# A change to a kernel

A Trainium2 kernel in raw Bass. Each change is traced through the code before it is run; then its result is given, and at the end why.

## The inputs

From the reference program:

~~~python
D_MODEL = 1024
BATCH = 1
SEQ = 512
DEPTH = 2
DEC_BATCH = 8
DEC_SEQ = 8
PAST_LEN = 2048
PAGE_SIZE = 128
N_MIXERS = 2
N_MLA_LAYERS = (DEPTH + N_MIXERS - 1) // N_MIXERS
N_SSM_LAYERS = DEPTH // N_MIXERS
N_HEADS = 16
D_NOPE = 64
D_ROPE = 32
D_V = 64
Q_LORA = 512
KV_LORA = 256
ROPE_THETA = 10000.0
Q_BLOCK = 128
D_IN_MLA = Q_LORA + KV_LORA + D_ROPE
GROUP_SIZE = 16
N_GROUPS = D_MODEL // GROUP_SIZE
STATE_DIM = 64
DT_MIN = 1e-3
DT_MAX = 1e-1
D_FF = 4 * D_MODEL
EPS = 1e-6
kernel_name = "hybrid_mla_s5_decoder_step"
~~~

The reference program's inputs, by name, type and shape:

~~~text
x_prompt: float32 [1, 512, 1024]
x_sample: float32 [8, 8, 1024]
cache_ckv: float32 [1, 160, 128, 256]
cache_kpe: float32 [1, 160, 128, 32]
state_ssm_re: float32 [1, 8, 64, 64]
state_ssm_im: float32 [1, 8, 64, 64]
page_table: int32 [8, 16]
norm_mix: float32 [2, 1024]
norm_mlp: float32 [2, 1024]
norm_final: float32 [1024]
mla_w_in: float32 [1, 1024, 800]
mla_q_norm: float32 [1, 512]
mla_kv_norm: float32 [1, 256]
mla_w_q_up: float32 [1, 512, 1536]
mla_w_kv_up: float32 [1, 256, 2048]
mla_w_o: float32 [1, 1024, 1024]
ssm_a_re: float32 [1, 64, 64]
ssm_a_im: float32 [1, 64, 64]
ssm_log_dt: float32 [1, 64]
ssm_b_re: float32 [1, 64, 64, 16]
ssm_b_im: float32 [1, 64, 64, 16]
ssm_c_re: float32 [1, 64, 16, 64]
ssm_c_im: float32 [1, 64, 16, 64]
ssm_d: float32 [1, 1024]
ssm_w_glu: float32 [1, 1024, 2048]
mlp_w1: float32 [2, 1024, 4096]
mlp_w2: float32 [2, 4096, 1024]
~~~

## The kernel

This version passes the check below. Parts that the changes do not touch are left out, as marked.

~~~python
from contextlib import ExitStack
import math
import concourse.bass as bass
from concourse import mybir
from concourse.alu_op_type import AluOpType as ALU
F32 = mybir.dt.float32
F32R = mybir.dt.float32r
BF16 = mybir.dt.bfloat16
I32 = mybir.dt.int32
ACT = mybir.ActivationFunctionType
AX = mybir.AxisListType
ds = bass.ds
P = 128
D = 1024
KT = D // P
SEQ, DEC_B, DEC_Q = 512, 8, 8
NS = DEC_B * DEC_Q
N = SEQ + NS
HALF = N // 2
HEADS, NOPE, ROPE, DV = 16, 64, 32, 64
QL_D, KV_D = 512, 256
HD = NOPE + ROPE
SCALE = HD ** -0.5
PAIRS = HEADS // 2
BLK = SEQ // P
PAGES, PAGE = 16, 128
# ... lines 27 to 33 left out
NC = N // T
PC = SEQ // T
SEG = 32
# ... lines 37 to 44 left out
HI, LO = 0, 1
# ... lines 46 to 49 left out
CREDIT = 1
class Tally:
    def __init__(self, sem):
        self.sem, self.n, self.i, self.stride, self.k = sem, 0, None, 0, 0
    def add(self, k=1):
# ... lines 55 to 62 left out
    def enter(self, i, stride):
        self.i, self.stride, self.k = i, stride, 0
    def leave(self, count):
        assert self.k == self.stride, (self.k, self.stride)
        self.n += count * self.stride
        self.i = None
def build(nc, I, O):
    ctx = ExitStack()
    with ctx:
        def sb(name, shape, dt=F32):
            return ctx.enter_context(nc.sbuf_tensor(name, shape, dt))
        def sem(name):
            return ctx.enter_context(nc.semaphore(name))
# ... lines 76 to 80 left out
        side, hR = sb_with_parts("side", [P, 2 * KT * N], [P, KT, 2, N], F32R)
# ... lines 82 to 88 left out
        ropeq = sb("ropeq", [P, N])
        ropek = sb("ropek", [P, N])
# ... lines 91 to 95 left out
        sq = sb("sq", [P, 2, N])
        kpR = sb("kpR", [P, N])
        acc = sb("acc", [P, N])
        rstd = sb("rstd", [P, N])
        tmpa = sb("tmpa", [P, 2, N])
# ... lines 101 to 105 left out
        def view(n):
            offset[0] += n
            assert offset[0] <= 18432, offset[0]
            return arena[:, offset[0] - n:offset[0]]
# ... lines 110 to 114 left out
        ckvT = view(2 * N).rearrange("p (r n) -> p r n", r=2)
        QL = view(2 * 1024).rearrange("p (r n) -> p r n", r=2)
        QPE = view(1024)
        OLT = view(2 * 1024).rearrange("p (r b n) -> p r b n", r=2, b=DEC_B)
        flat_c = view(2048)
        cq_tail = flat_z[:, offset[0] - HALF:offset[0]]
        CN = flat_c.rearrange("p (b n) -> p b n", b=DEC_B)
# ... lines 122 to 136 stand in the diff
        probT = view(2 * SEQ).rearrange("p (a t n) -> p a t n", a=2, t=BLK)
        offset[0] = mark - 1024
        SW = PAST + DEC_Q
        KP3 = cut_view(PAGES * 3 * ROPE).rearrange("p (g z n) -> p g z n", g=PAGES, z=3)
# ... lines 141 to 145 left out
        S = view(2 * SW).rearrange("p (a n) -> p a n", a=2)
# ... lines 147 to 154 left out
        KP0 = wraw[:, 1, :, :].rearrange("p k n -> p (k n)").rearrange("p (g n) -> p g n", n=ROPE)
# ... lines 156 to 181 left out
        view = in_arena
        U = flat_h.rearrange("p (g c) -> p g c", g=GROUPS)
        X = view(SEGS * GP * 2 * SEG).rearrange("p (s q a j) -> p s q a j", s=SEGS, a=2, j=SEG)
# ... lines 185 to 197 left out
        bank01 = ctx.enter_context(nc.psum_tensor("bank01", [P, 2, 512], F32))
        bank23 = ctx.enter_context(nc.psum_tensor("bank23", [P, 2, 512], F32))
        bank45 = ctx.enter_context(nc.psum_tensor("bank45", [P, 2, 512], F32))
        bank67 = ctx.enter_context(nc.psum_tensor("bank67", [P, 2, 512], F32))
# ... lines 202 to 208 stand in the diff
        HDR = nc.dram_tensor("s5_input", (D, T, NC), F32, kind="Internal").ap()
        ones_set = sem("ones_set")
        waited = sem("waited")
        const_in = sem("const_in")
# ... lines 213 to 231 left out
        var_ready = sem("var_ready")
        rstd_ready = sem("rstd_ready")
        h_ready = sem("h_ready")
# ... lines 235 to 238 left out
        pstep = sem("pstep")
# ... lines 240 to 252 stand in the diff
        kp3_hi, kp3_sb, new_hi, new_sb, qh_ready = (sem("kp3_hi"), sem("kp3_sb"), sem("new_hi"), sem("new_sb"),
# ... lines 254 to 263 left out
        y_made, yt_done, yt_sb, ca_made, kd_done, kd_sb = (sem("y_made"), sem("yt_done"), sem("yt_sb"),
                                                           sem("ca_made"), sem("kd_done"), sem("kd_sb"))
# ... lines 266 to 290 left out
        H_CKV, H_MIX1 = 0, 2
# ... lines 292 to 297 left out
        def halves(t):
            return t.rearrange("p (a n) -> p a n", a=2)
# ... lines 300 to 308 left out
        w_qup = I["mla_w_q_up"][0].rearrange("(k p) n -> p k n", p=P)
# ... lines 310 to 316 left out
        def apart(eng):
            eng.sem_inc(waited, 1)
# ... lines 319 to 324 left out
        def physical(eng, i, par, g):
            at = i * (2 * PAGES) + (par * PAGES + g)
# ... lines 327 to 334 stand in the diff
            def load_block(n, src, slot=None):
                slot = n % RAW if slot is None else slot
# ... lines 337 to 344 left out
            for half in range(2):
                cols = slice(half * (D // 2), (half + 1) * (D // 2))
# ... lines 347 to 356 left out
            sp.dma_start(ropek[64:128, :], I["c_ropek"]).then_inc(const_in, 16)
            sp.dma_start(ropeq[64:128, :], I["c_ropeq"]).then_inc(const_in, 16)
# ... lines 359 to 365 stand in the diff
            sp.wait_ge(w_lo, 3)
            c0 = QL_D + KV_D
# ... lines 368 to 381 stand in the diff
                    apart(sp)
                for a in range(2):
                    sp.dma_start(CSD[:, a, ds(c * QC, QC), :],
                                 CA[:, a, :, 1:9, :].rearrange("p q k o -> p q (k o)")).then_inc(cs_out, 16)
                sp.wait_ge(yt_sb, c + 1 + CREDIT)
                if not isinstance(c, int):
                    apart(sp)
                sp.dma_start(BSTD[:, ds(c * QC, QC), :, :], bstc[:, :, :, :]).then_inc(bs_out, 16)
                sp.wait_ge(kd_sb, c + 1 + CREDIT)
                if not isinstance(c, int):
                    apart(sp)
                for r in range(T):
                    s = T - 1 - r
                    sp.dma_start(KD[GS * r:GS * r + GS, ds(c * 8, 8), :].rearrange("i g n -> g i n"),
# ... lines 396 to 404 stand in the diff
                    dst = pages[:, 0, g, :] if isinstance(g, int) else\
# ... lines 406 to 418 stand in the diff
            def load_pages(i, par):
                at = [physical(sp, i, par, g) for g in range(PAGES)]
# ... lines 421 to 499 left out
        def _(pool):
# ... lines 501 to 507 left out
            def rest_of_weights(p):
                pool.wait_ge(wq_hi, p + 1)
                if not isinstance(p, int):
                    apart(pool)
                for h in range(2):
                    for to, at, n in ((0, 0, HD), (96, 80, 16), (112, 64, 16)):
                        pool.tensor_tensor(wqL[:, :, h, to:to + n], wq_raw[h][:, :, at:at + n],
                                           wqH[:, :, h, to:to + n].bitcast(F32), ALU.subtract).then_inc(wq_lo, 1)
# ... lines 516 to 522 left out
            for j, (x, y) in enumerate(((0, 0), (1, 1), (0, 1), (1, 0))):
                pool.tensor_tensor(tw(j), f(x), Bn[:, y, :, :], ALU.mult).then_inc(pstep, 1)
            pool.wait_ge(pstep, 4)
# ... lines 526 to 536 stand in the diff
                        .unsqueeze(3).to_broadcast(shape)
                    tv = lambda j: tp[:, j, 0:QC * n * GS].rearrange("p (z a b) -> p z a b", a=n, b=GS)
                    b = [t.unsqueeze(2).to_broadcast(shape) for t in (b_re, b_im)]
# ... lines 540 to 542 left out
                pool.wait_ge(ca_made, p * 2 + CREDIT)
# ... lines 544 to 557 left out
                apart(pool)
                pool.wait_ge(cs_out, p * 32 + CREDIT)
# ... lines 560 to 573 stand in the diff
                    apart(pool)
# ... lines 575 to 635 left out
        def _(pe):
            for s in (t_done, pv_done, sc_done, dt_done, ov_done, olt_done, uk_done, yt_done, kd_done):
                pe.sem_inc(s, CREDIT)
            def transpose(out, in_, rows=None):
                k = in_.shape[0]
                b = in_.base_partition()
                return pe.transpose(out, in_, ident[b:b + k, b:b + k])
# ... lines 643 to 724 left out
            for m in range(1, 7):
# ... lines 726 to 745 left out
                if m == 6:
                    pe.wait_ge(var_ready, 1)
                    turn_powers()
                pe.wait_ge(tile_free, T_A + max(m - 2, 0))
# ... lines 750 to 765 stand in the diff
                pe.wait_ge(p_sb, p * 8 + (u + 1 + CREDIT))
                for t in range(blk + 1):
                    ins = transpose(bank23[:, u % 2, t * P:(t + 1) * P], probs[u % 3][:, t * P:(t + 1) * P])
# ... lines 769 to 774 stand in the diff
                        ins = pe.matmul(bank45[64 * h:64 * h + 64, 0, blk * P:(blk + 1) * P],
                                        V[:, t, 64 * h:64 * h + 64], probT[:, h, t, :],
                                        start=(t == 0), stop=(t == blk))
# ... lines 778 to 785 stand in the diff
            def chunk_lags(p):
                pe.wait_ge(yt_sb, p + 1 + CREDIT)
                pe.wait_ge(ca_made, p * 2 + 2 + CREDIT)
                pe.wait_ge(bbD_sb, p * 2 + 3)
                for a in range(2):
                    for q in range(QC):
                        ins = pe.matmul(bank7[2 * GS * q:2 * GS * (q + 1), 0:P],
                                        bbD[:, a, q, :],
# ... lines 794 to 867 stand in the diff
                    pe.wait_ge(page_in[par][g // 2], b * 32 + 32 * par)
                if g == 0:
                    if first:
# ... lines 871 to 883 left out
            def group_scores(b, par, g):
                n = DEC_Q if g == 8 else 256
                bank = bank45[:, g % 2, 0:n]
# ... lines 887 to 891 left out
                cols = slice(new, new + DEC_Q) if isinstance(b, int) else ds(new, DEC_Q)
                first = True
                for wp, parts in PASSES:
                    for xp in parts:
                        for r in range(2):
                            rhs = cT[g % 3][:, xp, r, :] if g < 8 else ckvN[:, xp, r, cols]
                            pe.matmul(bank, QLb[:, par, wp, r, :], rhs, start=first, stop=False)
                            first = False
# ... lines 900 to 1143 left out
        def _(act):
            for s in (sig_ready, o_sb, p_exp, sc_sb, dt_a, yt_sb):
                act.sem_inc(s, CREDIT)
            def copy(out, in_, scale=1.0):
                return act.activation(out, in_, ACT.Copy, scale=scale)
# ... lines 1149 to 1190 left out
            def cut_block(n, raw=None, place=None):
                raw = n % RAW if raw is None else raw
                place = n % CUT if place is None else place
                q = n // RAW if isinstance(n, int) else None
                act.wait_ge(w_loaded[raw], loads(n, raw))
                if not (isinstance(n, int) and n < CUT):
# ... lines 1197 to 1203 stand in the diff
                ins.then_inc(wq_hi, 1)
            def cut_tokens(dst, ready, r0):
                for k in range(KT):
                    act.wait_ge(ready, r0 + k + 1 if r0 is not None else 1)
                    act.activation(dst[:, k, HI, :], hT[:, k, :], ACT.Copy).then_inc(h_hi, 1)
# ... lines 1209 to 1219 left out
            for m in range(6):
# ... lines 1221 to 1230 left out
                if m < 2:
                    copy(halves(ckvT[:, m, :]), src).then_inc(tile_free, 1)
                else:
                    act.activation(halves(cqH[:, m - 2, :]), src, ACT.Identity,
                                   scale=vecs[:, V_Q + m - 2:V_Q + m - 1]).then_inc(cq_hi, 1)
                if m < 2:
                    c_turned(m)
# ... lines 1238 to 1244 stand in the diff
                if m == 4:
                    cut_queries_of(0)
# ... lines 1247 to 1254 left out
            def unit_exp(p, u):
                n = (UNITS[u][1] + 1) * P
                act.wait_ge(nm_ready, p * 8 + (u + 1))
                act.activation(score_banks[u % 3][:, 0:n], score_banks[u % 3][:, 0:n], ACT.Exp,
                               bias=stat[:, u % 3:u % 3 + 1],
                               accum_out=stat[:, 3 + u % 3:4 + u % 3]).then_inc(p_exp, 1)
            def unit_turned(p, u):
                blk = UNITS[u][1]
                act.wait_ge(t_done, p * 8 + (u + 1 + CREDIT))
                act.wait_ge(pv_done, p * 8 + (u // 2 * 2 + CREDIT))
                copy(probT[:, u % 2, 0:blk + 1, :].rearrange("p t n -> p (t n)"), bank23[:, u % 2, 0:(blk + 1) * P])\
                    .then_inc(pt_sb, 1)
            def heads_out(p):
                act.wait_ge(pv_done, p * 8 + 8 + CREDIT)
                copy(hT[:, ds(p, 1), 0:SEQ].rearrange("p o n -> p (o n)"), bank45[:, 0, :]).then_inc(o_sb, 2)
# ... lines 1270 to 1302 stand in the diff
                    act.wait_ge(sc_done, ring_free(b, g))
                copy(cT[g % 3][:, HI, :, :].rearrange("p r n -> p (r n)"), bank01[:, g % 2, :]).then_inc(ct_hi, 1)
                if g % 2 == 0:
                    copy(kpT3[0:3 * ROPE, g % 3, :], bank23[0:3 * ROPE, 1, 0:256]).then_inc(kt_a, 1)
            def cut_keys(b, par):
                if isinstance(b, int) and b < 2:
                    act.wait_ge(keys0_in, 16 * 2 * PAGES)
# ... lines 1310 to 1314 left out
            def cut_queries(b, par):
                cols = slice(b * P, (b + 1) * P) if isinstance(b, int) else ds(b * P, P)
# ... lines 1317 to 1348 left out
            def probs_out(b, j):
# ... lines 1350 to 1352 left out
                if j < 4:
                    copy(PT[:, 4 * j:4 * j + 4, :].rearrange("p g n -> p (g n)"), bank6[:, :]).then_inc(dt_a, 1)
# ... lines 1355 to 1360 stand in the diff
                ins = copy(kpeN3[ROPE * z:ROPE * z + ROPE, :], kpR[64:96, SEQ:N])
# ... lines 1362 to 1520 left out
        def _(dve):
# ... lines 1522 to 1524 left out
            def own(ins):
                step.add()
                return ins.then_inc(dstep, 1)
            def settle():
                dve.wait_ge(dstep, step.now())
# ... lines 1530 to 1653 left out
            dve.tensor_scalar(v0e[:, SEQ:N], bank45[:, 1, 0:NS], EPS / D, EPS * EPS, ALU.mult, ALU.add).then_inc(rows_sb, 1)
            add_square(Q_CQ, 0)
            rest_of_latent(0)
            powers(2)
# ... lines 1658 to 1664 stand in the diff
            powers(4)
# ... lines 1666 to 1686 left out
            bank = in_banks[6 % 3]
            own(tt(halves(tmpa[64:96, 0, :]), bank[64:96, :, 0:HALF], halves(ropek[64:96, :]), ALU.mult))
            tt(halves(tmpa[64:96, 1, :]), bank[96:128, :, 0:HALF], halves(ropek[96:128, :]), ALU.mult)\
                .then_inc(tile_free, 1)
            latent_rstd(1, QL_D)
# ... lines 1692 to 1701 stand in the diff
            dve.wait_ge(pw_sb, 1)
            own(dve.tensor_copy(a8[:, 0, :], PW[:, 8, :]))
            own(dve.tensor_copy(a8[:, 1, :], PW[:, 17, :]))
            settle()
# ... lines 1706 to 1760 stand in the diff
                dve.wait_ge(kp3_hi, b + 1)
                tt(KP3[:, :, 2, :], KP[:, par, :, :], KP3[:, :, 0, :].bitcast(F32), ALU.subtract).then_inc(kp3_sb, 1)
            def rest_of_queries(b, par):
                dve.wait_ge(qh_ready, b + 1)
                cols = slice(b * P, (b + 1) * P) if isinstance(b, int) else ds(b * P, P)
# ... lines 1766 to 2088 left out
    arrays, ins, outs = {}, {}, {}
# ... lines 2090 to 2092 left out
        ins[name] = nc.dram_tensor(f"in_{name}", a.shape, mybir.dt.from_np(a.dtype), kind="ExternalInput").ap()
# ... lines 2094 to 2098 left out
~~~

## The check

Each version is built for the chip and then run in the instruction-level simulator with its race detector on. The run must end, and the outputs must be finite and agree with the reference within bounds. A version can fail by a data race, a semaphore race, a deadlock, NaN or inf, wrong values, a read of memory that it has not written, or a refusal by the build. The simulator fills memory that was never written with NaN and refuses most reads of bytes that still belong to an earlier tile.

## Change 1, to the kernel above

~~~diff
--- before.py
+++ after.py
@@ -122,15 +122,17 @@
         Cp = view(2 * GP * GS).rearrange("p (a q i) -> p a q i", a=2, q=GP)
         mark = offset[0]
         cqH = cut_view(4 * N).rearrange("p (r n) -> p r n", r=4)
-        qT = view(2 * N).rearrange("p (h n) -> p h n", h=2)
-        kT = view(2 * SEQ).rearrange("p (h n) -> p h n", h=2)
+        qT = [view(2 * N).rearrange("p (h n) -> p h n", h=2), sq[:, :, :]]
+        kT = [t.rearrange("p (h n) -> p h n", h=2)
+              for t in (view(2 * SEQ), tmpa.rearrange("p a n -> p (a n)")[:, 0:2 * SEQ])]
         V = view(BLK * P).rearrange("p (t n) -> p t n", t=BLK)
         wqH = cut_view(4 * 2 * P).rearrange("p (k h n) -> p k h n", k=4, h=2)
         wqL = wR[:, 1].rearrange("p a k n -> p (a k n)")[:, 0:1024].rearrange("p (k h n) -> p k h n", k=4, h=2)
         wq_raw = [wraw[:, s].rearrange("p k n -> p (k n)")[:, N:N + 4 * HD].rearrange("p (k n) -> p k n", k=4) for s in (0, 3)]
         cq_lo = [[wrawR[:, at + HALF * a:at + HALF * a + HALF] for a in range(2)] for at in (3 * 1024, 0, 2 * 1024, 2 * 1024 + N)]
         cq_lo[3][1] = cq_tail
-        wkv = view(2 * 2 * P).rearrange("p (r c h n) -> p r c h n", r=2, c=2, h=2)
+        wkv = [t.rearrange("p (r c h n) -> p r c h n", r=2, c=2, h=2) for t in (view(2 * 2 * P), side[:, 8704:9216])]
+        swapped_part = ropek[64:96, 0:2 * NS].rearrange("p (h n) -> p h n", h=2)
         ukT = view(4 * P).rearrange("p (a n) -> p a n", a=4)
         probs_area = view(2 * SEQ)
         probs = [probs_area[:, 0:SEQ], probs_area[:, SEQ:2 * SEQ], side[:, 8192:8192 + SEQ]]
@@ -202,7 +204,7 @@
         bank6, bank7 = bank67[:, 0, :], bank67[:, 1, :]
         pair = [bank01, bank23]
         in_banks = [bank01, bank23, bank67]
-        score_banks = [bank01[:, 0, :], bank01[:, 1, :], bank6[:, :]]
+        score_banks = [bank01[:, 0, :], bank01[:, 1, :], bank45[:, 1, :]]
         BSTD = nc.dram_tensor("s5_in_to_state", (P, GP, 2, P), F32, kind="Internal").ap()
         CSD = nc.dram_tensor("s5_state_to_out", (P, 2, GP, P), F32, kind="Internal").ap()
         KD = nc.dram_tensor("s5_in_to_out", (P, GROUPS, P), F32, kind="Internal").ap()
@@ -240,13 +242,13 @@
         dprep = sem("dprep")
         kpe_raw = sem("kpe_raw")
         nat_done, nat_sb = sem("nat_done"), sem("nat_sb")
-        hw_in, wq_hi, wq_lo, cq_hi = sem("hw_in"), sem("wq_hi"), sem("wq_lo"), sem("cq_hi")
-        q_done, qn_sb, qr_sb = sem("q_done"), sem("qn_sb"), sem("qr_sb")
+        hw_in, wq_in, wq_hi, wq_lo, cq_hi = (
+            [sem("hw_in0"), sem("hw_in1")], sem("wq_in"), sem("wq_hi"), sem("wq_lo"), sem("cq_hi"))
+        q_done, qn_sb = sem("q_done"), sem("qn_sb")
         k_done, k_sb, v_done, v_sb = sem("k_done"), sem("k_sb"), sem("v_done"), sem("v_sb")
         uk_done, uk_sb, ql_done, ql_sb = sem("uk_done"), sem("uk_sb"), sem("ql_done"), sem("ql_sb")
         s_done, nm_ready, p_exp, p_sb = sem("s_done"), sem("nm_ready"), sem("p_exp"), sem("p_sb")
         t_done, pt_sb, pv_done, o_sb = sem("t_done"), sem("pt_sb"), sem("pv_done"), sem("o_sb")
-        tab_in = sem("tab_in")
         page_in = [[sem(f"page_in{a}{c}") for c in range(4)] for a in range(2)]
         page0_in, keys0_in = sem("page0_in"), sem("keys0_in")
         keys_in = [sem(f"keys_in{a}") for a in range(2)]
@@ -327,8 +329,12 @@
             return eng.value_load(ptab[0:1, at:at + 1] if isinstance(at, int) else ptab[0:1, ds(at, 1)],
                                   min_val=0, max_val=I["cache_ckv"].shape[1] - 1)
         UNITS = [(h, blk) for blk in range(BLK) for h in range(2)]
-        def before(u, ring):
-            return max(u - ring + 1, 0)
+        def ring_of_units(p, u):
+            if u >= 3:
+                return p * 8 + (u - 2) + CREDIT
+            if isinstance(p, int) and p == 0:
+                return None
+            return p * 8 + ((7, 8, 6)[u] - 8) + CREDIT
         block = ctx.enter_context(nc.Block())
         @block.sync
         def _(sp):
@@ -359,7 +365,7 @@
             sp.dma_start(cmask[:, :], I["c_cmask"]).then_inc(const_in, 16)
             sp.dma_start(nmask[:, :], I["c_nmask"]).then_inc(const_in, 16)
             sp.dma_start(ptab[:, :], I["page_table"].rearrange("a b -> (a b)").rearrange("(o n) -> o n", o=1))\
-                .then_inc(tab_in, 16)
+                .then_inc(const_in, 16)
             for m in (4, 5):
                 load_block(m, col(w_in, 0, IN_COL[m]))
             sp.wait_ge(w_hi, 3)
@@ -368,14 +374,15 @@
             sp.dma_start(wraw[:, 2, :, 64:96], w_in[:, :, c0:c0 + 32]).then_inc(w_loaded[2], 16)
             sp.dma_start(wraw[:, 2, :, 96:112], w_in[:, :, c0 + 16:c0 + 32]).then_inc(w_loaded[2], 16)
             sp.dma_start(wraw[:, 2, :, 112:128], w_in[:, :, c0:c0 + 16]).then_inc(w_loaded[2], 16)
-            def pair_weights(p):
+            def query_weights(p):
                 for h in range(2):
-                    sp.dma_start(wq_raw[h], w_qup[:, :, ds(p * (2 * HD) + h * HD, HD)]).then_inc(hw_in, 16)
+                    sp.dma_start(wq_raw[h], w_qup[:, :, ds(p * (2 * HD) + h * HD, HD)]).then_inc(wq_in, 16)
+            def pair_weights(p, par):
                 for r in range(2):
                     for c in range(2):
-                        sp.dma_start(wkv[:, r, c, :, :],
+                        sp.dma_start(wkv[par][:, r, c, :, :],
                                      w_kvup[:, r, ds(p * (2 * P), 2 * P)].rearrange("p (h c n) -> p c h n", h=2, c=2)
-                                     [:, c]).then_inc(hw_in, 16)
+                                     [:, c]).then_inc(hw_in[par], 16)
             def chunk_out(c):
                 sp.wait_ge(ca_made, c * 2 + 2 + CREDIT)
                 if not isinstance(c, int):
@@ -396,9 +403,11 @@
                                  kdc[:, P - GS * s:2 * P - GS * s]).then_inc(kd_out, 16)
             sp.wait_ge(w_hi, 5)
             sp.wait_ge(w_lo, 5)
-            pair_weights(0)
-            sp.wait_ge(tab_in, 16)
+            query_weights(0)
+            pair_weights(0, 0)
+            sp.wait_ge(const_in, 16 * 5)
             sp.wait_ge(blk_done, B_B)
+            pair_weights(1, 1)
             def first_pages(p):
                 for j in range(2):
                     g = p * 2 + j
@@ -406,13 +415,35 @@
                         pages[:, 0, ds(g, 1), :].rearrange("p o n -> p (o n)")
                     sp.dma_start(dst, I["cache_ckv"][0][ds(physical(sp, 0, 0, g), 1)].rearrange("o p n -> (o p) n"))\
                         .then_inc(page0_in, 16)
-            with sp.Fori(0, PAIRS - 1) as p:
-                sp.wait_ge(uk_done, p + 1 + CREDIT)
+                for j in range(4):
+                    g = p * 4 + j
+                    sp.dma_start(KP0[:, ds(g, 1), :].rearrange("p o n -> p (o n)"),
+                                 I["cache_kpe"][0][ds(physical(sp, 0, 0, g), 1)].rearrange("o p n -> (o p) n"))\
+                        .then_inc(keys0_in, 16)
+            def loads_of_pair(p, par):
+                sp.wait_ge(v_done, p + 1)
                 apart(sp)
-                pair_weights(p + 1)
+                pair_weights(p + 2, par)
+                chunk_out(p - 1)
+                sp.wait_ge(wq_lo, p * 6 + 12)
+                apart(sp)
+                query_weights(p + 2)
                 first_pages(p)
-                chunk_out(p)
-            first_pages(PAIRS - 1)
+            sp.wait_ge(wq_hi, 1)
+            sp.wait_ge(wq_lo, 6)
+            query_weights(1)
+            sp.wait_ge(v_done, 1)
+            pair_weights(2, 0)
+            sp.wait_ge(wq_lo, 12)
+            query_weights(2)
+            first_pages(0)
+            loads_of_pair(1, 1)
+            with sp.Fori(0, PAIRS // 2 - 2) as i:
+                loads_of_pair(i * 2 + 2, 0)
+                loads_of_pair(i * 2 + 3, 1)
+            for p in (PAIRS - 2, PAIRS - 1):
+                chunk_out(p - 1)
+                first_pages(p)
             sp.wait_ge(q_done, 2 * PAIRS)
             for m in (0, 1, 3):
                 load_block(B_B + m, col(w_o, 0, m))
@@ -526,11 +557,11 @@
             pool.tensor_tensor(bb[:, 0], tw(0), tw(1), ALU.subtract).then_inc(bb_made, 1)
             pool.tensor_tensor(bb[:, 1], tw(2), tw(3), ALU.add).then_inc(bb_made, 1)
             pool.wait_ge(bb_made, 2)
-            pool.wait_ge(tab_in, 16)
+            pool.wait_ge(const_in, 16 * 5)
             pool.wait_ge(blk_done, B_B)
-            def chunk_of_pair(p):
-                if not isinstance(p, int):
-                    rest_of_weights(p)
+            def chunk_of_pair(p, last=False):
+                if not last:
+                    rest_of_weights(p + 1)
                 def chunk_product(n, out, b_re, b_im):
                     shape = [P, QC, n, GS]
                     pw = lambda a: PW[:, 9 * a:9 * a + n, ds(p * QC, QC)].rearrange("p k q -> p q k")\
@@ -560,14 +591,10 @@
                 apart(pool)
                 pool.tensor_tensor(CA[:, 0].rearrange("p q k o -> p (q k o)"), t[0], t[1], ALU.add).then_inc(ca_made, 1)
                 pool.tensor_tensor(CA[:, 1].rearrange("p q k o -> p (q k o)"), t[2], t[3], ALU.subtract).then_inc(ca_made, 1)
-                for j in range(4):
-                    g = p * 4 + j
-                    pool.dma_start(KP0[:, ds(g, 1), :].rearrange("p o n -> p (o n)"),
-                                   I["cache_kpe"][0][ds(physical(pool, 0, 0, g), 1)].rearrange("o p n -> (o p) n"))\
-                        .then_inc(keys0_in, 16)
             chunk_of_pair(0)
-            with pool.Fori(1, PAIRS) as p:
+            with pool.Fori(1, PAIRS - 1) as p:
                 chunk_of_pair(p)
+            chunk_of_pair(PAIRS - 1, True)
             def load_keys(i, par):
                 pool.wait_ge(kp3_sb, i * 2 + (par - 1))
                 if not isinstance(i, int):
@@ -750,16 +777,19 @@
                 block_mm(B_A + m, in_banks[m % 3], from_h, True, True)
             pe.wait_ge(pw_sb, 1)
             sum_squares(1, Q_MLP0)
-            pe.wait_ge(const_in, 16 * 4)
+            pe.wait_ge(const_in, 16 * 5)
             pe.wait_ge(tile_free, T_B)
             pe.wait_ge(mask_cut, 2)
-            def unit_scores(p, u):
+            def unit_scores(p, par, u):
                 h, blk = UNITS[u]
-                pe.wait_ge(p_sb, p * 8 + (before(u, 3) + CREDIT))
+                if u < 2:
+                    pe.wait_ge(qn_sb, p * 4 + (2 * u + 2))
+                    pe.wait_ge(k_sb, p * 2 + (u + 1))
+                if ring_of_units(p, u) is not None:
+                    pe.wait_ge(p_sb, ring_of_units(p, u))
                 n = (blk + 1) * P
                 bank = score_banks[u % 3]
-                pe.matmul(bank[:, 0:n], qT[0:HD, h, blk * P:(blk + 1) * P], kT[0:HD, h, 0:n],
-                          start=True, stop=False)
+                pe.matmul(bank[:, 0:n], qT[par][:, h, blk * P:(blk + 1) * P], kT[par][:, h, 0:n], start=True, stop=False)
                 pe.matmul(bank[:, blk * P:n], ident16[:, :], cmask16[:, :], start=False, stop=True).then_inc(s_done, 1)
             def unit_turn(p, u):
                 h, blk = UNITS[u]
@@ -769,6 +799,9 @@
                 ins.then_inc(t_done, 1)
             def pair_values(p, u):
                 blk = UNITS[u][1]
+                if u == 0:
+                    pe.wait_ge(v_sb, p + 1)
+                    pe.wait_ge(o_sb, p * 2 + CREDIT)
                 pe.wait_ge(pt_sb, p * 8 + (u + 2))
                 for t in range(blk + 1):
                     for h in range(2):
@@ -778,8 +811,7 @@
                 ins.then_inc(pv_done, 2)
             def chunk_turn(p):
                 pe.wait_ge(y_made, p * 2 + 2 + CREDIT)
-                pe.wait_ge(ql_sb, p * 4 + 4 + CREDIT)
-                for a, bank in enumerate((bank45[:, 1, :], bank7)):
+                for a, bank in enumerate((bank6, bank7)):
                     for q in range(QC):
                         ins = transpose(bank[:, q * P:(q + 1) * P], Y[:, a, q, :])
                 ins.then_inc(yt_done, 1)
@@ -794,74 +826,111 @@
                                         CA[:, a, q, 0:8, :].rearrange("p k o -> p (k o)"),
                                         start=(a == 0), stop=(a == 1))
                 ins.then_inc(kd_done, 1)
-            def keys_product(p):
-                pe.wait_ge(hw_in, p * 96 + 96)
+            def keys_product(p, par):
+                pe.wait_ge(hw_in[par], (p - par) * 32 + 64)
                 for r in range(2):
-                    ins = pe.matmul(bank6[:, :], wkv[:, r, 0, :, :].rearrange("p h n -> p (h n)"), ckvT[:, r, 0:SEQ],
+                    ins = pe.matmul(bank6[:, :], wkv[par][:, r, 0, :, :].rearrange("p h n -> p (h n)"), ckvT[:, r, 0:SEQ],
                                     start=(r == 0), stop=(r == 1))
                 ins.then_inc(k_done, 1)
-            def pair_of_heads(p, last):
-                pe.wait_ge(hw_in, p * 96 + 96)
+            def query_product(p, h, banks):
                 pe.wait_ge(wq_lo, p * 6 + 6)
-                for h in range(2):
-                    for a in range(2):
-                        cols = slice(a * HALF, (a + 1) * HALF)
-                        for j, (w, x) in enumerate(((wqH, HI), (wqH, LO), (wqL, HI))):
-                            for k in range(4):
-                                ins = pe.matmul(pair[h][:, a, 0:HALF], w[:, k, h, :], cqH[:, k, cols] if x == HI else cq_lo[k][a],
-                                                start=(j == k == 0), stop=(j == 2 and k == 3))
-                    ins.then_inc(q_done, 1)
-                pe.wait_ge(h_ready, H_CKV + 2)
-                pe.wait_ge(var_ready, 2)
-                if isinstance(p, int) and p == 0:
-                    keys_product(p)
-                pe.wait_ge(qn_sb, p * 2 + 1)
-                pe.wait_ge(qr_sb, p * 2 + 1)
-                pe.wait_ge(k_sb, p * 2 + 1)
-                pe.wait_ge(kpe_raw, 1)
-                unit_scores(p, 0)
-                pe.wait_ge(o_sb, p * 2 + CREDIT)
-                pe.wait_ge(yt_sb, p + CREDIT)
+                for a in range(2):
+                    cols = slice(a * HALF, (a + 1) * HALF)
+                    for j, (w, x) in enumerate(((wqH, HI), (wqH, LO), (wqL, HI))):
+                        for k in range(4):
+                            ins = pe.matmul(banks[:, a, 0:HALF], w[:, k, h, :], cqH[:, k, cols] if x == HI else cq_lo[k][a],
+                                            start=(j == k == 0), stop=(j == 2 and k == 3))
+                ins.then_inc(q_done, 1)
+            def values_product(par):
                 for t in range(BLK):
                     for r in range(2):
-                        ins = pe.matmul(bank45[:, 1, t * P:(t + 1) * P], ckvT[:, r, t * P:(t + 1) * P],
-                                        wkv[:, r, 1, :, :].rearrange("p h n -> p (h n)"), start=(r == 0), stop=(r == 1))
+                        ins = pe.matmul(bank7[:, t * P:(t + 1) * P], ckvT[:, r, t * P:(t + 1) * P],
+                                        wkv[par][:, r, 1, :, :].rearrange("p h n -> p (h n)"), start=(r == 0), stop=(r == 1))
                 ins.then_inc(v_done, 1)
+            def turn_up_keys(par, bank):
                 for h in range(2):
                     for r in range(2):
-                        ins = transpose(bank45[0:NOPE, 0, (2 * h + r) * P:(2 * h + r + 1) * P], wkv[:, r, 0, h, :])
+                        ins = transpose(bank[0:NOPE, (2 * h + r) * P:(2 * h + r + 1) * P], wkv[par][:, r, 0, h, :])
                 ins.then_inc(uk_done, 1)
-                pe.wait_ge(qn_sb, p * 2 + 2)
-                pe.wait_ge(qr_sb, p * 2 + 2)
-                pe.wait_ge(k_sb, p * 2 + 2)
-                unit_scores(p, 1)
+            def latent_queries(p, par):
                 pe.wait_ge(uk_sb, p + 1)
-                pe.wait_ge(ql_sb, p * 4 + CREDIT)
-                pe.wait_ge(kd_sb, p + CREDIT)
+                pe.wait_ge(qn_sb, p * 4 + 4)
                 for h in range(2):
                     for r in range(2):
-                        ins = pe.matmul(bank7[:, (2 * h + r) * NS:(2 * h + r + 1) * NS], ukT[0:NOPE, 2 * h + r, :],
-                                        qT[0:NOPE, h, SEQ:N], start=True, stop=True)
+                        ins = pe.matmul(bank6[:, (2 * h + r) * NS:(2 * h + r + 1) * NS], ukT[0:NOPE, 2 * h + r, :],
+                                        qT[par][0:NOPE, h, SEQ:N], start=True, stop=True)
                 ins.then_inc(ql_done, 1)
-                for u in range(8):
-                    if u + 2 < 8:
-                        unit_scores(p, u + 2)
-                    if u == 4:
-                        chunk_turn(p)
-                    if u == 6 and not last:
-                        keys_product(p + 1)
-                    if u == 7:
-                        chunk_lags(p)
-                    unit_turn(p, u)
-                    if u == 2:
-                        pe.wait_ge(v_sb, p + 1)
-                    if u >= 2 and u % 2 == 0:
-                        pair_values(p, u - 2)
+            def pair_of_heads(p, par, first=False, last=False):
+                unit_turn(p, 0)
+                unit_turn(p, 1)
+                unit_scores(p, par, 4)
+                if not first:
+                    pe.wait_ge(v_sb, p + 1)
+                    chunk_lags(p - 1)
+                if not last:
+                    pe.wait_ge(ql_sb, p * 4 + 4 + CREDIT)
+                    keys_product(p + 1, 1 - par)
+                unit_scores(p, par, 5)
+                unit_turn(p, 2)
+                pair_values(p, 0)
+                unit_scores(p, par, 6)
+                unit_turn(p, 3)
+                if not last:
+                    pe.wait_ge(k_sb, p * 2 + 4)
+                    if first:
+                        pe.wait_ge(v_sb, 1)
+                    else:
+                        pe.wait_ge(kd_sb, p + CREDIT)
+                    query_product(p + 1, 0, bank67)
+                unit_scores(p, par, 7)
+                unit_turn(p, 4)
+                pair_values(p, 2)
+                unit_turn(p, 5)
+                if not last:
+                    pe.wait_ge(qn_sb, p * 4 + 6)
+                    query_product(p + 1, 1, bank67)
+                unit_turn(p, 6)
+                pair_values(p, 4)
+                if not last:
+                    if first:
+                        pe.wait_ge(kpe_raw, 2)
+                    unit_scores(p + 1, 1 - par, 0)
+                unit_turn(p, 7)
+                if not last:
+                    unit_scores(p + 1, 1 - par, 1)
+                    pe.wait_ge(qn_sb, p * 4 + 8)
+                else:
+                    pe.wait_ge(ql_sb, 4 * PAIRS + CREDIT)
+                    pe.wait_ge(kd_sb, PAIRS - 1 + CREDIT)
+                chunk_turn(p)
+                if not last:
+                    unit_scores(p + 1, 1 - par, 2)
                 pair_values(p, 6)
-            pair_of_heads(0, False)
-            with pe.Fori(1, PAIRS - 1) as p:
-                pair_of_heads(p, False)
-            pair_of_heads(PAIRS - 1, True)
+                if not last:
+                    pe.wait_ge(yt_sb, p + 1 + CREDIT)
+                    unit_scores(p + 1, 1 - par, 3)
+                    turn_up_keys(1 - par, bank6)
+                    values_product(1 - par)
+                    latent_queries(p + 1, 1 - par)
+            for h in range(2):
+                query_product(0, h, pair[h])
+            pe.wait_ge(h_ready, H_CKV + 2)
+            pe.wait_ge(var_ready, 2)
+            keys_product(0, 0)
+            turn_up_keys(0, bank45[:, 0, :])
+            values_product(0)
+            pe.wait_ge(kpe_raw, 1)
+            for u in range(3):
+                unit_scores(0, 0, u)
+            pe.wait_ge(k_sb, 2)
+            latent_queries(0, 0)
+            unit_scores(0, 0, 3)
+            pair_of_heads(0, 0, first=True)
+            with pe.Fori(0, PAIRS // 2 - 1) as i:
+                pair_of_heads(i * 2 + 1, 1)
+                pair_of_heads(i * 2 + 2, 0)
+            pair_of_heads(PAIRS - 1, 1, last=True)
+            chunk_lags(PAIRS - 1)
             def turn_pages(b, par, g):
                 first = isinstance(b, int) and b == 0
                 if g % 2 == 0 and not first:
@@ -1197,7 +1266,9 @@
                     act.wait_ge(blk_done, n - CUT + 1)
                 act.activation(wR[:, place, HI, :, :], wraw[:, raw, :, :], ACT.Copy).then_inc(w_hi, 1)
             def cut_queries_of(p):
-                act.wait_ge(hw_in, p * 96 + 96)
+                act.wait_ge(wq_in, p * 32 + 32)
+                if not (isinstance(p, int) and p == 0):
+                    act.wait_ge(q_done, p * 2)
                 for h in range(2):
                     for to, at, n in ((0, 0, HD), (96, 80, 16), (112, 64, 16)):
                         ins = act.activation(wqH[:, :, h, to:to + n], wq_raw[h][:, :, at:at + n], ACT.Copy)
@@ -1238,7 +1309,7 @@
                 if m == 2:
                     act.wait_ge(r0_stat, 2)
                     act.activation(stat[:, BLK + 1:2 * BLK + 2], stat[:, BLK + 1:2 * BLK + 2], ACT.Sqrt).then_inc(r0_root, 1)
-                    act.wait_ge(const_in, 16 * 4)
+                    act.wait_ge(const_in, 16 * 5)
                     act.wait_ge(head_in, 16 * 7)
                     copy(ident16[:, :], ident[:, :]).then_inc(mask_cut, 1)
                     copy(cmask16[:, :], cmask[:, :]).then_inc(mask_cut, 1)
@@ -1270,33 +1341,57 @@
             def chunk_turned(p):
                 act.wait_ge(yt_done, p + 1 + CREDIT)
                 act.wait_ge(bs_out, p * 16 + CREDIT)
-                for a, bank in enumerate((bank45[:, 1, :], bank7)):
+                for a, bank in enumerate((bank6, bank7)):
                     ins = copy(bstc[:, :, a, :], bank.rearrange("p (q n) -> p q n", q=QC))
                 ins.then_inc(yt_sb, 1)
+            def chunk_inputs(p):
                 act.wait_ge(kd_done, p + CREDIT)
                 for half in range(2):
                     rows = slice(64 * half, 64 * half + 64)
                     copy(bbD[rows, :, :, GS * half:GS * half + GS], bb[rows, :, ds(p * QC, QC), :]).then_inc(bbD_sb, 1)
-            def pair_of_heads(p, last):
+            def keys_out(p, par):
                 act.wait_ge(k_done, p + 1)
-                copy(kT[0:NOPE, 0, :], bank6[0:NOPE, :]).then_inc(k_sb, 1)
-                copy(kT[0:NOPE, 1, :], bank6[NOPE:P, :]).then_inc(k_sb, 1)
+                for h in range(2):
+                    copy(kT[par][0:NOPE, h, :], bank6[64 * h:64 * h + 64, :]).then_inc(k_sb, 1)
+            def up_keys_out(p, bank):
                 act.wait_ge(uk_done, p + 1 + CREDIT)
-                copy(ukT[0:NOPE, :, :].rearrange("p a n -> p (a n)"), bank45[0:NOPE, 0, :]).then_inc(uk_sb, 1)
-                unit_exp(p, 0)
-                unit_exp(p, 1)
-                for u in range(8):
-                    unit_turned(p, u)
-                    if u + 2 < 8:
-                        unit_exp(p, u + 2)
-                    if u == 1 and not last:
-                        cut_queries_of(p + 1)
-                    if u == 5:
-                        chunk_turned(p)
+                copy(ukT[0:NOPE, :, :].rearrange("p a n -> p (a n)"), bank[0:NOPE, :]).then_inc(uk_sb, 1)
+            def pair_of_heads(p, par, last=False):
+                if not last:
+                    cut_queries_of(p + 1)
+                unit_exp(p, 3)
+                unit_turned(p, 0)
+                unit_turned(p, 1)
+                if not last:
+                    keys_out(p + 1, 1 - par)
+                unit_exp(p, 4)
+                unit_exp(p, 5)
+                unit_turned(p, 2)
+                unit_turned(p, 3)
+                unit_exp(p, 6)
+                unit_turned(p, 4)
+                unit_exp(p, 7)
+                unit_turned(p, 5)
+                chunk_inputs(p)
+                unit_turned(p, 6)
+                unit_turned(p, 7)
+                if not last:
+                    unit_exp(p + 1, 0)
+                chunk_turned(p)
+                if not last:
+                    unit_exp(p + 1, 1)
+                    unit_exp(p + 1, 2)
+                    up_keys_out(p + 1, bank6)
                 heads_out(p)
-            with act.Fori(0, PAIRS - 1) as p:
-                pair_of_heads(p, False)
-            pair_of_heads(PAIRS - 1, True)
+            keys_out(0, 0)
+            up_keys_out(0, bank45[:, 0, :])
+            for u in range(3):
+                unit_exp(0, u)
+            pair_of_heads(0, 0)
+            with act.Fori(0, PAIRS // 2 - 1) as i:
+                pair_of_heads(i * 2 + 1, 1)
+                pair_of_heads(i * 2 + 2, 0)
+            pair_of_heads(PAIRS - 1, 1, last=True)
             def pages_turned(b, par, g):
                 act.wait_ge(ct_done, b * 8 + (g + 1))
                 if not (isinstance(b, int) and b == 0 and g < 3):
@@ -1355,6 +1450,7 @@
                 else:
                     copy(PTN[0:DEC_Q, :], bank6[0:DEC_Q, 0:P]).then_inc(dt_a, 1)
             act.wait_ge(ql_sb, 4 * PAIRS + CREDIT)
+            act.wait_ge(ca_made, 2 * PAIRS + CREDIT)
             cut_keys(0, 0)
             copy(ckvN[:, HI, :, :], ckvT[:, :, SEQ:N])
             for z in range(3):
@@ -1658,7 +1754,7 @@
             cut_rest(5)
             add_square(Q_CQ + 1, 1)
             rest_of_latent(1)
-            dve.wait_ge(const_in, 16 * 4)
+            dve.wait_ge(const_in, 16 * 5)
             dve.wait_ge(rows_done, 2)
             tt(ropek[64:128, 0:SEQ], ropek[64:128, 0:SEQ], bank45[64:128, 0, :], ALU.mult)
             tt(ropek[64:128, SEQ:N], ropek[64:128, SEQ:N], bank45[64:128, 1, 0:NS], ALU.mult).then_inc(rows_sb, 1)
@@ -1692,10 +1788,14 @@
             dve.wait_ge(tile_free, T_B)
             own(tt(kpR[64:96, :], tmpa[64:96, 0, :], tmpa[64:96, 1, :], ALU.add))
             settle()
-            for h in range(2):
-                ins = dve.tensor_copy(kT[64:96, h, :], kpR[64:96, 0:SEQ])
-            ins.then_inc(kpe_raw, 1)
+            def rotary_keys(par):
+                for at in (64, 96):
+                    ins = dve.tensor_copy(kT[par][at:at + ROPE, :, :],
+                                          kpR[64:96, 0:SEQ].unsqueeze(1).to_broadcast([ROPE, 2, SEQ]))
+                ins.then_inc(kpe_raw, 1)
+            rotary_keys(0)
             dve.wait_ge(rstd_ready, 2)
+            own(dve.tensor_scalar(ropeq[0:NOPE, :], rstd[0:NOPE, :], SCALE, None, ALU.mult))
             own(tt(ropeq[64:128, :], ropeq[64:128, :], rstd[64:128, :], ALU.mult))
             own(dve.tensor_reduce(same[:, :], ident.rearrange("p (j o) -> p o j", o=GS), AX.X, ALU.add))
             own(dve.memset(kdc[:, 0:P], 0.0))
@@ -1706,55 +1806,86 @@
             def unit_max(p, u):
                 n = (UNITS[u][1] + 1) * P
                 dve.wait_ge(s_done, p * 8 + (u + 1))
-                dve.wait_ge(p_exp, p * 8 + (before(u, 3) + CREDIT))
+                if ring_of_units(p, u) is not None:
+                    dve.wait_ge(p_exp, ring_of_units(p, u))
                 dve.tensor_reduce(stat[:, u % 3:u % 3 + 1], score_banks[u % 3][:, 0:n], AX.X, ALU.max, negate=True)\
                     .then_inc(nm_ready, 1)
             def unit_scale(p, u):
                 n = (UNITS[u][1] + 1) * P
                 dve.wait_ge(p_exp, p * 8 + (u + 1 + CREDIT))
-                dve.wait_ge(t_done, p * 8 + (before(u, 3) + CREDIT))
+                if ring_of_units(p, u) is not None:
+                    dve.wait_ge(t_done, ring_of_units(p, u))
                 c = u % 3
                 own(dve.reciprocal(stat[:, 32 + c:33 + c], stat[:, 3 + c:4 + c]))
                 settle()
                 dve.tensor_scalar(probs[c][:, 0:n], score_banks[c][:, 0:n], stat[:, 32 + c:33 + c], None, ALU.mult)\
                     .then_inc(p_sb, 1)
-            with dve.Fori(0, PAIRS) as p:
-                step.enter(p, 4 + 8)
+            def queries_out(p, par, h, banks):
+                dve.wait_ge(q_done, p * 2 + (h + 1))
+                tt(halves(qT[par][:, h, :]), banks[:, :, 0:HALF], halves(ropeq[:, :]), ALU.mult).then_inc(qn_sb, 1)
+                tt(swapped_part[:, h, :], banks[96:128, 1, HALF - NS:HALF], ropeq[96:128, SEQ:N], ALU.mult).then_inc(qn_sb, 1)
+            def rotary_rows(p, par):
+                dve.wait_ge(qn_sb, p * 4 + 4)
                 for h in range(2):
-                    dve.wait_ge(q_done, p * 2 + (h + 1))
-                    dve.scalar_tensor_tensor(out=halves(qT[0:NOPE, h, :]), in0=pair[h][0:NOPE, :, 0:HALF], scalar=SCALE,
-                                             in1=halves(rstd[0:NOPE, :]), op0=ALU.mult, op1=ALU.mult).then_inc(qn_sb, 1)
-                    own(tt(halves(tmpa[64:96, 0, :]), pair[h][64:96, :, 0:HALF], halves(ropeq[64:96, :]), ALU.mult))
-                    own(tt(halves(tmpa[64:96, 1, :]), pair[h][96:128, :, 0:HALF], halves(ropeq[96:128, :]), ALU.mult))
-                    settle()
-                    tt(qT[64:96, h, :], tmpa[64:96, 0, :], tmpa[64:96, 1, :], ALU.add).then_inc(qr_sb, 1)
-                    dve.wait_ge(qr_sb, p * 2 + (h + 1))
-                unit_max(p, 0)
+                    tt(QPE[0:ROPE, :].rearrange("p (t h) -> p t h", h=HEADS)[:, :, ds(p * 2 + h, 1)],
+                       qT[par][64:96, h, SEQ:N].unsqueeze(2), swapped_part[:, h, :].unsqueeze(2), ALU.add).then_inc(ql_sb, 1)
+            def latent_queries(p):
+                dve.wait_ge(ql_done, p + 1)
                 for h in range(2):
-                    dve.tensor_copy(QPE[0:ROPE, :].rearrange("p (t h) -> p t h", h=HEADS)[:, :, ds(p * 2 + h, 1)],
-                                    qT[64:96, h, SEQ:N].unsqueeze(2)).then_inc(ql_sb, 1)
-                unit_max(p, 1)
-                def latent_queries():
-                    dve.wait_ge(ql_done, p + 1)
-                    for h in range(2):
-                        dve.tensor_copy(QL[:, :, :].rearrange("p r (t h) -> p r t h", h=HEADS)[:, :, :, ds(p * 2 + h, 1)],
-                                        bank7[:, 2 * h * NS:(2 * h + 2) * NS].rearrange("p (r t o) -> p r t o", r=2, o=1))\
-                            .then_inc(ql_sb, 1)
-                for u in range(8):
-                    unit_scale(p, u)
-                    if u + 2 < 8:
-                        unit_max(p, u + 2)
-                    if u == 0:
-                        latent_queries()
-                    if u == 1:
-                        dve.wait_ge(v_done, p + 1)
-                        dve.tensor_copy(V[:, :, :].rearrange("p t n -> p (t n)"), bank45[:, 1, :]).then_inc(v_sb, 1)
+                    dve.tensor_copy(QL[:, :, :].rearrange("p r (t h) -> p r t h", h=HEADS)[:, :, :, ds(p * 2 + h, 1)],
+                                    bank6[:, 2 * h * NS:(2 * h + 2) * NS].rearrange("p (r t o) -> p r t o", r=2, o=1))\
+                        .then_inc(ql_sb, 1)
+            def values_out(p):
+                dve.wait_ge(v_done, p + 1)
+                dve.wait_ge(pv_done, p * 8 + CREDIT)
+                dve.tensor_copy(V[:, :, :].rearrange("p t n -> p (t n)"), bank7[:, :]).then_inc(v_sb, 1)
+            def lags_out(p):
                 dve.wait_ge(kd_done, p + 1 + CREDIT)
                 dve.wait_ge(kd_out, p * (16 * T) + CREDIT)
                 dve.scalar_tensor_tensor(out=kdc[:, P:P + GS], in0=same[:, :], scalar=vecs[:, ds(p + V_D, 1)],
                                          in1=bank7[:, 0:GS], op0=ALU.mult, op1=ALU.add)
                 dve.tensor_copy(kdc[:, P + GS:2 * P], bank7[:, GS:P]).then_inc(kd_sb, 1)
-                step.leave(PAIRS)
+            def pair_of_heads(p, par, first=False, last=False):
+                unit_max(p, 2)
+                unit_max(p, 3)
+                unit_scale(p, 1)
+                unit_scale(p, 2)
+                values_out(p)
+                latent_queries(p)
+                unit_scale(p, 3)
+                unit_max(p, 4)
+                if not first:
+                    lags_out(p - 1)
+                unit_max(p, 5)
+                unit_scale(p, 4)
+                unit_max(p, 6)
+                unit_scale(p, 5)
+                if not last:
+                    queries_out(p + 1, 1 - par, 0, bank67)
+                unit_max(p, 7)
+                unit_scale(p, 6)
+                unit_scale(p, 7)
+                if not last:
+                    queries_out(p + 1, 1 - par, 1, bank67)
+                    unit_max(p + 1, 0)
+                    unit_scale(p + 1, 0)
+                    unit_max(p + 1, 1)
+                    rotary_rows(p + 1, 1 - par)
+            for h in range(2):
+                queries_out(0, 0, h, pair[h])
+            unit_max(0, 0)
+            rotary_keys(1)
+            unit_scale(0, 0)
+            unit_max(0, 1)
+            rotary_rows(0, 0)
+            pair_of_heads(0, 0, first=True)
+            with dve.Fori(0, PAIRS // 2 - 1) as i:
+                step.enter(i, 2 * 8)
+                pair_of_heads(i * 2 + 1, 1)
+                pair_of_heads(i * 2 + 2, 0)
+                step.leave(PAIRS // 2 - 1)
+            pair_of_heads(PAIRS - 1, 1, last=True)
+            lags_out(PAIRS - 1)
             dve.wait_ge(s_done, 8 * PAIRS)
             dve.wait_ge(t_done, 8 * PAIRS + CREDIT)
             def rest_of_keys(b, par):
~~~

### Trace

1. Inventory, in diff order.
 - Views: `qT`, `kT`, `wkv` become two-deep, in arena, `sq`, `tmpa` and `side[:, 8704:9216]`; `swapped_part` lies in `ropek[64:96]`.
 - `score_banks[2]` moves from bank6 to `bank45[:, 1, :]`.
 - Semaphores: `hw_in` becomes a pair, `wq_in` is new, `qr_sb` and `tab_in` go, `const_in` gains a DMA.
 - `before` becomes `ring_of_units`.
 - SP: weights load further ahead, `chunk_out` lags a pair, KP0 loads arrive from Pool.
 - Pool: `rest_of_weights(p + 1)`, last pair peeled.
 - PE: the pair body is reordered; scores use 128 rows; bank6/bank7 are shared by keys, values, queries and chunks.
 - ACT: body reordered, with `keys_out`, `up_keys_out`, `chunk_inputs`; a `ca_made` wait is added.
 - DVE: `rotary_keys`, `queries_out`, `rotary_rows`, `values_out`, `lags_out`; body reordered.

2. Spaces. `side` has 2*8*576 = 9216 columns; `probs[2]` ends at 8704 and `wkv[1]` fills 8704:9216. `kT[1]` needs 1024 of the 1152 columns of `tmpa`. Both fit. `side` is filled only after `blk_done` reaches `B_B`. Later users of `side` are in omitted lines.

3. Do 128 contraction rows give the right score? `queries_out` writes rows 64:96 as q times one ropeq part and 96:128 as the swapped q times the other. `rotary_keys` writes the rotary key to both at 64 and at 96, so the sum equals the old rotary sum. Rows 0:64 carry SCALE through `ropeq[0:NOPE]`. New columns 512:576 are half 1, columns 224:288, matching `HALF - NS:HALF`. Inputs of `rotary_rows` both start at partition 64. The values hold.

4. Semaphore totals. `const_in`: ropek, ropeq, cmask, nmask, ptab give 80, matching `16 * 5`. `hw_in[par]`: four DMAs per pair give 64; pair 0 waits 64, pair 1 waits 64 on the other, pair 2 waits 128. `wq_in`: 32 per pair. `keys0_in`: 4 loads times 8 pairs times 16 = 512 = `16 * 2 * PAGES`. SP runs `loads_of_pair` for 1, then 2..5, and `first_pages` for 0..7 altogether; `chunk_out` covers 0..6 as the removed loop did.

5. Ring of scores. Slot 0 was last used by unit 6 (count 7), slot 1 by unit 7 (8), slot 2 by unit 5 (6); `(7, 8, 6)[u] - 8` names exactly those. For u = 3 the wait is for count 1. This closes for the score banks, stat and probs.

6. Bank6 and bank7 for pair p. `keys_product(p+1)` waits `ql_sb` 4p+4, after DVE read the latent queries. `query_product(p+1, 0)` waits `k_sb` 2p+4 and `kd_sb` p, or `v_sb` 1 first. The second head waits `qn_sb` 4p+6, `chunk_turn` 4p+8, and the up-key transposes `yt_sb` p+1. `latent_queries` waits `uk_sb`. All close.

7. Could the delayed SP chunk output deadlock? `loads_of_pair(1)` waits `kd_sb` 1 from `lags_out(0)`, in DVE's pair 1. PE and ACT reach that point with weights of pair 2, which SP issued earlier. The `wq_lo` 18 it needs next comes from Pool's `chunk_of_pair(1)`, at its head, after ACT's cut in pair 1. No cycle appears.

8. Bank23 is the transpose ring. PE writes it in `unit_turn`: `bank23[:, u % 2, t * P:(t + 1) * P]`. ACT reads it in `unit_turned`: `copy(probT..., bank23[:, u % 2, ...]).then_inc(pt_sb, 1)`. Does anything stop turn u from overwriting the half still being read for u-2? The body of `unit_turn` is fully visible between the diff and the following lines: its only wait is `p_sb, p * 8 + (u + 1 + CREDIT)`. There is no `pt_sb` wait.

9. How did the old order cover this? Old ACT ran `unit_turned(p, u)` and then `unit_exp(p, u + 2)`. Thus `p_sb` for unit 2 required `unit_scale(2)`, which required `p_exp` for unit 2, issued on ACT after turned 0. The Trainium skill's ScalarE queue is strict FIFO, and its pages on PSUM describe the same. The protection was implicit in the exp order.

10. New ACT order: exp 0, 1, 2 (prologue, or tail of the previous pair), then exp 3, turned 0, turned 1, keys_out, exp 4, exp 5, turned 2, turned 3, exp 6. Exp 2 now precedes turned 0. PE for pair 0: turn 0, turn 1, scores 4 (`p_sb` for unit 1), `ql_sb` 4, keys_product(1), scores 5 (`p_sb` for unit 2), turn 2 (`p_sb` for unit 2), and only then `pair_values(p, 0)` with its `pt_sb` 2 wait.

11. Is there an indirect chain to turned 0? `ql_sb` 4 comes from DVE: max 2, max 3, scale 1, scale 2, values_out, latent_queries. Their waits are `s_done` up to 4, `p_exp` up to unit 2, `t_done` absent for u < 3 in pair 0, `v_done`, `pv_done` of the earlier pair, and `ql_done`. `unit_max(3)` needs `p_exp` 1 only. `hw_in[1]` comes from DMA. None needs ACT beyond exp 2. In later pairs `chunk_lags(p - 1)` adds `v_sb`, `yt_sb`, `ca_made` and `bbD_sb` of the previous chunk; `ca_made` does not need turned 0 of pair p, and the others also predate it.

12. So turn 2 writes `bank23[:, 0, 0:256]` while ACT's turned 0 may be reading `bank23[:, 0, 0:128]`: same bytes, same bank. The Trainium skill's PSUM page states that a TensorE write and a ScalarE read on one bank and quadrant together raise a collision, without arbitration.

13. Other turns. Turn 3 follows `pair_values(0)`, whose `pt_sb` 2 covers turned 1. Turn 4 needs turned 2; `p_sb` for unit 4 implies only exp 4, and `k_sb` implies only keys_out, both ahead of turned 2 on ACT, so it is open too. Turn 5 follows `pair_values(2)` with `pt_sb` 4, closed. Turn 6 needs `p_sb` from exp 6, which precedes turned 4, open again. Turns 0 and 1 of the next pair follow exps issued after turned 6 and turned 7, closed.

14. Weighing: arithmetic, counts and the other rings close; the bank23 reuse is unordered in every pair, first at unit 2 of pair 0. Timing may put ACT ahead, but no semaphore does. The forecast is that the race detector reports PE's transpose into bank23 against ACT's copy out of it.

Verdict before the run: it fails with a data race (chance of passing: 12 in 100).

### Result

The version failed with a data race.

~~~text
PsumBankConflict: PSUM bank conflict (core 0): PE WRITE(bank23) and the earlier Activation READ(bank23) both use PSUM bank 2, partitions 0-31, and nothing orders them: the earlier instruction is Activation instruction #88 and engine PE is only synchronized with Activation instructions through #80.
Prior Instruction I-10426 : ACT Activation wait:S[pv_done]>=1 out=[dt.float32@arena_set+17408:[[18432, 128], [1, 128]]] in=[dt.float32@bank23_set:[[1024, 128], [1, 128]], 0, 1, 0] func=ActivationFunctionType.Copy  update:S[pt_sb]++1
Current Instruction I-4709 :  PE Matmult wait:S[p_sb]>=4 out=[dt.float32@bank23_set:[[1024, 128], [1, 128]]] in=[dt.float32@ident_set:[[128, 128], [1, 128]], dt.float32@side_set+8192:[[9216, 128], [1, 128]]] start_tensor_calc=True stop_tensor_calc=True is_transpose=True tile_size=(128, 128) tile_position=(0, 0) 
~~~

## Trying a fix

Steps 8 to 12 found this. The Matmult's `S[p_sb]>=4` and its input at side 8192 are turn 2 of pair 0; Activation #88 reads `bank23[:, 0, 0:128]` for turned 0, while PE knows Activation only through #80. `unit_turn` must wait for the copy of turn u - 2, which also closes turns 4 and 6 of step 13.

~~~diff
--- before.py
+++ after.py
@@ -794,4 +794,6 @@
             def unit_turn(p, u):
                 h, blk = UNITS[u]
+                if u >= 2:
+                    pe.wait_ge(pt_sb, p * 8 + (u - 1))
                 pe.wait_ge(p_sb, p * 8 + (u + 1 + CREDIT))
                 for t in range(blk + 1):
~~~

`pt_sb` carries no credit and stands at p * 8 + u - 1 once turned u - 2 is done, so turns 2 to 7 are ordered after the last read of their bank. Turns 0 and 1 remain ordered through the exps. PE has already issued the scores, keys and `pair_values` that ACT needs before each counted copy, so no cycle appears. The main risk is a second fault in left-out lines, such as Pool's chunk waits or the later use of `side`. Chance of passing: 75 in 100.

The patched version passed the check.

The run bears out the cause and shows no second fault; the patched version was not run on a chip. The patch cures the fault. The waits on turns 3, 5 and 7 add no order, since `pair_values` has already waited for the same counts on PE. What it gives up is the overlap of turns 2, 4 and 6 with the copies from the same bank.

## Why change 1 failed

The deciding rule, in the message and the Trainium skill's PSUM page, is that accesses by two engines to one bank and quadrant must be ordered. Before the change, ACT's copy of a unit stood ahead of the exp two units later, so `p_sb` carried the order. The page reports a hardware error and wrong reads on overlap, so a run on a chip can fail whenever the two overlap.

The trace in hindsight. The forecast was right. Steps 8 to 12 decided it. The last sentence of step 11 says too much of `v_sb`: the count p + 1 comes from `values_out(p)`, after scale 2 of pair p, and nothing orders it ahead of turned 0. It does not need turned 0 either, so the conclusion of the step stands. Step 13 holds for turn 4: the `unit_scores(p, par, 7)` before it waits for `p_sb` of unit 4, the same count as the turn's own wait, so only exp 4 is proved. Turns 4 and 6, also named there, are closed in the patched version. Its pass supports the closures of steps 4 to 7, whose lines the added wait leaves unchanged. Step 2 set the later users of `side` aside as left out, and the verdict did not rest on them.

To carry over. When a software pipeline issues an engine's later work ahead of its copy out of a PSUM ring, recheck every slot reuse that was ordered only through the old issue order, and find the wait that proves the copy finished.
